# A change to a kernel

A Trainium2 kernel in raw Bass. Each change is traced through the code before it is run; then its result is given, and at the end why.

## The inputs

From the reference program:

~~~python
D_MODEL = 1024
BATCH = 1
SEQ = 256
DEPTH = 1
CHUNK = 64
MIX_WIDTH = D_MODEL
HGRN_WIDTH = MIX_WIDTH // 2
HGRN_HEAD_DIM = 128
HGRN_HEADS = HGRN_WIDTH // HGRN_HEAD_DIM
POOL_WIDTH = MIX_WIDTH - HGRN_WIDTH
POOL_WINDOWS = (2, 4, 8, 16)
N_POOL_GROUPS = len(POOL_WINDOWS)
POOL_GW = POOL_WIDTH // N_POOL_GROUPS
IN_COLS = 4 * HGRN_WIDTH + POOL_WIDTH
N_EXPERTS = 32
TOP_K = 4
D_FF = D_MODEL
SWIGLU_LIMIT = 7.0
SWIGLU_ALPHA = 1.702
EXPERT_BLOCK = 256
NORM_EPS = 1e-6
kernel_name = 'hybrid_hgrn2_pool_moe'
_drawn_inputs = setup_inputs
def setup_inputs(seed: int = 0) -> dict:
    key = jax.random.key(seed)
    ks = jax.random.split(key, 20)
    def nrm(k, shape, scale):
        return jax.random.normal(k, shape, jnp.float32) * scale
    return {
        'x': nrm(ks[0], (BATCH, SEQ, D_MODEL), 1.0),
        'norm1_g': 1.0 + nrm(ks[1], (DEPTH, D_MODEL), 0.02),
        'w_in': nrm(ks[2], (DEPTH, D_MODEL, IN_COLS), D_MODEL ** -0.5),
        'hgrn_lb': nrm(ks[3], (DEPTH + 1, HGRN_WIDTH), 0.5),
        'hgrn_norm_g': 1.0 + nrm(ks[4], (DEPTH, HGRN_HEAD_DIM), 0.02),
        'pool_w': nrm(ks[5], (DEPTH, N_POOL_GROUPS, POOL_GW, POOL_GW), POOL_GW ** -0.5),
        'pool_scale': 1.0 + nrm(ks[6], (DEPTH, POOL_WIDTH), 0.02),
        'w_out': nrm(ks[7], (DEPTH, MIX_WIDTH, D_MODEL), MIX_WIDTH ** -0.5),
        'norm2_g': 1.0 + nrm(ks[8], (DEPTH, D_MODEL), 0.02),
        'router_w': nrm(ks[9], (DEPTH, D_MODEL, N_EXPERTS), D_MODEL ** -0.5),
        'router_b': nrm(ks[10], (DEPTH, N_EXPERTS), 0.01),
        'w_gate': nrm(ks[11], (DEPTH, N_EXPERTS, D_MODEL, D_FF), D_MODEL ** -0.5),
        'b_gate': nrm(ks[12], (DEPTH, N_EXPERTS, D_FF), 0.01),
        'w_up': nrm(ks[13], (DEPTH, N_EXPERTS, D_MODEL, D_FF), D_MODEL ** -0.5),
        'b_up': nrm(ks[14], (DEPTH, N_EXPERTS, D_FF), 0.01),
        'w_down': nrm(ks[15], (DEPTH, N_EXPERTS, D_FF, D_MODEL), D_FF ** -0.5),
        'b_down': nrm(ks[16], (DEPTH, N_EXPERTS, D_MODEL), 0.01),
        'norm_f_g': 1.0 + nrm(ks[17], (D_MODEL,), 0.02),
    }
def setup_inputs(seed=0):
    import zlib
    import numpy as np
    out = dict(_drawn_inputs(seed))
    spreads = {}
    factors = {'b_gate': 8.0, 'b_up': 21.642, 'b_down': 8.0, 'norm_f_g': 8.307}
    for name, (base, spread) in spreads.items():
        noise = np.random.default_rng([zlib.crc32(name.encode()), seed]).standard_normal(out[name].shape)
        drawn = base * np.exp(spread * noise) if base else spread * noise
        out[name] = __import__('jax').numpy.asarray(drawn.astype(out[name].dtype))
    for name, factor in factors.items():
        out[name] = (out[name] * factor).astype(out[name].dtype)
    return out
~~~

## The kernel

This version passes the check below. Parts that the changes do not touch are left out, as marked.

~~~python
from contextlib import ExitStack
import numpy as np
import concourse.bass as bass
from concourse import mybir
ALU = mybir.AluOpType
ACT = mybir.ActivationFunctionType
AX = mybir.AxisListType
F32 = mybir.dt.float32
I32 = mybir.dt.int32
U32 = mybir.dt.uint32
P = 128
D = 1024
SEQ = 256
T = SEQ // P
KC = D // P
HALF = 512
NH = D // HALF
HEADS = 4
CHUNK = 64
LEVELS = (128, 64, 32, 16, 8, 4, 2, 1)
SMALL = 32
WINDOWS = (2, 4, 8, 16)
E = 32
TOPK = 4
SLOTS = 64
PASSES = SEQ // SLOTS
PAIRS = E // 2
BODIES = PAIRS // 2
ROWS = 2
RING = 16
QUARTERS = KC // ROWS
CPP = 3 * QUARTERS * 2
FRONT = 14
AHEAD = 1
LIMIT = 7.0
ALPHA = 1.702
EPS = 1e-6
TAB = PASSES * E + 2
def layer_constants():
    t = np.arange(P)
    parts = {
        "ident": np.eye(P),
        "before": (t[:, None] < t[None, :]) * 1.0,
        "ones": np.ones((P, P)),
        "slot": np.tile(np.arange(SLOTS), (P, 1)),
        "expert": np.tile(np.arange(E), (P, 1)),
    }
    s, u = t[:, None] % SMALL, np.arange(SMALL)[None, :]
    masks = [(s // h % 2 == 0) & (u // h == s // h + 1) for h in LEVELS if h < SMALL] + [s == u]
    parts["masks"] = np.concatenate(masks, 1)
    w = max(WINDOWS)
    parts["thrice"] = (t[:, None] % E == np.arange(E)[None, :]) * 1.0
    parts["short"] = np.tile(np.concatenate([n / np.minimum(np.arange(1, w + 1), n) for n in WINDOWS]), (P, 1))
    at, cols = {}, 0
    for k, a in parts.items():
        at[k] = (cols, a.shape[1])
        cols += a.shape[1]
    return np.concatenate([a.astype(np.float32) for a in parts.values()], 1), at
def hybrid_hgrn2_pool_moe(nc, A, out):
    _, const_at = layer_constants()
# ... lines 61 to 64 left out
    with ExitStack() as ctx:
        sems = {}
        def sem(name):
            if name not in sems:
                sems[name] = ctx.enter_context(nc.semaphore(name))
            return sems[name]
        def sb(name, shape, dt=F32):
            return ctx.enter_context(nc.sbuf_tensor(name, shape, dt))
        bank = [ctx.enter_context(nc.psum_tensor(f"bank{i}", [P, HALF], F32)) for i in range(8)]
# ... lines 74 to 76 left out
        consts = sb("consts", [P, sum(n for _, n in const_at.values())])
        work = sb("work", [P, 13056])
        which_rows = sb("which", [3 * E, 2, P])
        at = [0]
        def view(n):
            at[0] += n
            return work[:, at[0] - n:at[0]]
        hT = view(KC * SEQ).rearrange("p (c t) -> p c t", c=KC)
        vv = view(T * HALF).rearrange("p (t n) -> p t n", t=T)
        scT = view(HEADS * T * P).rearrange("p (a t) -> p a t", t=P)
        scX = view(HEADS * P).rearrange("p (h t) -> p h t", t=P)
        fs = view(HEADS * SEQ)
        ks = view(HEADS * SEQ)
        bs = view(HEADS * SEQ)
        qs = view(HEADS * SEQ)
        lv = [view(HEADS * SEQ) for _ in range(4)]
        gg = fs.rearrange("p (t n) -> p t n", t=T)
        picked = work[:, 2048 + 1024 + 1024 + 512 + 1024:][:, 0:6 * 256].rearrange("p (l x) -> p l x", l=6)
        ob = qs.rearrange("p (t n) -> p t n", t=T)
        osq = lv[0].rearrange("p (t n) -> p t n", t=T)
        sigg = lv[1].rearrange("p (t n) -> p t n", t=T)
        ocT = work[:, at[0] - 2048:at[0]].rearrange("p (c t) -> p c t", c=KC)
        uu = hn[:, 0, :].rearrange("p (g t) -> p g t", g=HEADS)
        cs = hn[:, 1, :].rearrange("p (g t) -> p g t", g=HEADS)
        at[0] = 0
        xsT = [view(KC * P).rearrange("p (c s) -> p c s", c=KC) for _ in range(2)]
        bias = view(D)
        at[0] = 2048 + 4096
        gt, sg, up, yy, spare = (view(D) for _ in range(5))
        actT = view(D).rearrange("p (c s) -> p c s", c=KC)
        gtT = view(T * P)
        pick = view(T * P).rearrange("p (t s) -> p t s", t=T)
        pickg = view(T * P).rearrange("p (t s) -> p t s", t=T)
        assert at[0] <= 13056
        which = which_rows[:]
        def small(name, n, dt=F32):
            return sb(name, [P, n], dt)
        g1, g2 = small("g1", KC), small("g2", KC)
        lbr = sb("lbr", [P, 2, HEADS])
        lb, oml = small("lb", HEADS), small("oml", HEADS)
        pool_w = sb("pool_w_sb", [P, HEADS, P])
        pool_s, hnorm = small("pool_s", HEADS), small("hnorm", 1)
        router = sb("router", [P, KC, E])
        rbias = small("rbias", E)
        ss, ms, rstd, expo = small("ss", 8), small("ms", 8), small("rstd", 8), small("expo", 8)
        expo2 = small("expo2", 8)
        ssb, rstdb, rstdc = small("ssb", 4), small("rstdb", 2), small("rstdc", 2)
        ssc, msb, msc = small("ssc", 4), small("msb", 2), small("msc", 2)
        two = small("two", HEADS)
        logits = sb("logits", [P, T, E])
        top = sb("top", [P, T, 8])
        topi = sb("topi", [P, T, 8], U32)
        ntop, psum_, rps = small("ntop", T), small("psum_", T), small("rps", T)
        prob = sb("prob", [P, T, TOPK])
        hit = sb("hit", [P, T * TOPK, E])
        hitg = sb("hitg", [P, T * TOPK, E])
        chosen = sb("chosen", [P, T, E])
        posn = sb("posn", [P, T, E])
        table = sb("table", [P, 2 * T, TAB])
        cur = sb("cur", [P, 2 * T, 2])
        most = small("most", 1)
        flag = sb("flag", [P, 1], I32)
        def const(name):
            a, n = const_at[name]
            return consts[:, a:a + n]
        ident, before, ones, thrice = const("ident"), const("before"), const("ones"), const("thrice")
        slot_no, expert_no = const("slot"), const("expert")
        masks = const("masks").rearrange("p (l t) -> p l t", t=SMALL)
        short = const("short").rearrange("p (g t) -> p g t", g=len(WINDOWS))
        landed = [sem(f"landed{s}") for s in range(RING)]
        ring_read = sem("ring_read")
        def slot_of(i, j):
            return (FRONT + CPP * i + j) % RING
        def landed_at(n, i, j):
            turns = (FRONT + CPP * i + j) // RING + (slot_of(i, j) >= FRONT)
            return 16 * turns + n * (16 * 2 * CPP // RING)
        BACK = FRONT - RING + 1
        aside = ((19, (gt, sg)), (21, (up, yy)), (26, (actT.rearrange("p c s -> p (c s)"),
                                                       xsT[1].rearrange("p c s -> p (c s)"))),
                 (33, (work[:, 3072:4096], work[:, 4096:5120])), (40, (work[:, 5120:6144], spare)))
        def chunk(pair, j):
            w = A[("w_gate", "w_up", "w_down")[j // (2 * QUARTERS)]]
            c = ROWS * (j % (2 * QUARTERS) // 2)
            return w[0, pair * 2 + j % 2].rearrange("(c p) n -> p c n", p=P)[:, c:c + ROWS, :]
        def load_aside(eng, k):
            j, rows = aside[k]
            for c in range(ROWS):
                eng.dma_start(rows[c], chunk(j // CPP, j % CPP)[:, c, :]).then_inc(sem(f"aside_in{k}"), 16)
        def from_aside(eng, k):
            j, rows = aside[k]
            eng.wait_ge(sem(f"aside_in{k}"), 16 * ROWS)
            eng.wait_ge(ring_read, AHEAD + j + BACK)
            for c in range(ROWS):
                ins = eng.tensor_copy(ring[:, slot_of(0, j), c], rows[c])
            ins.then_inc(landed[slot_of(0, j)], 16)
        def aside_used(eng, k):
            j = aside[k][0]
            eng.wait_ge(landed[slot_of(0, j)], landed_at(0, 0, j))
        def w_out_half(s):
            return ring[:, 2 * s:2 * s + 2].rearrange("p s c n -> p (s c) n")
        def front_block(s):
            return ring[:, 2 * s:2 * s + 2].rearrange("p s c n -> p (s c n)").rearrange("p (c n) -> p c n", c=KC)
        def overflowed(eng):
            eng.wait_ge(sem("flag_ready"), 1)
            return eng.value_load(flag[0:1, 0:1], min_val=0, max_val=1)
        def product_done(eng, name, b, s):
            if b == 0:
                eng.wait_ge(sem(name), 1)
            else:
                eng.wait_ge(ring_read, AHEAD + 2 * s + 2)
        def lvl(b, half):
            return b.rearrange("p (n two h) -> p n two h", two=2, h=half)
        block = ctx.enter_context(nc.Block())
        @block.sync
        def _(sp):
            for t in range(T):
                sp.dma_start(x[:, t, :], x_dram[:, t, :]).then_inc(sem(f"x_in{t}"), 16)
            for s, col in enumerate((1, 0, 2, 4, 3)):
                if s:
                    sp.dma_start(front_block(s), w_in[:, :, col * HALF:(col + 1) * HALF]).then_inc(sem(f"front_in{s}"), 16)
                    continue
                for h in range(2):
                    r = slice(h * HALF // 2, (h + 1) * HALF // 2)
                    sp.dma_start(front_block(s)[:, :, r],
                                 w_in[:, :, col * HALF:(col + 1) * HALF][:, :, r]).then_inc(sem(f"front_in0_{h}"), 16)
            for s, h in ((5, 1), (6, 0)):
                sp.dma_start(w_out_half(s), w_out[:, 4 * h:4 * h + 4, :]).then_inc(sem(f"front_in{s}"), 16)
            first = [j for j, _ in aside]
            for j in range(2 * CPP):
                if j not in first:
                    if j + BACK > 0:
                        sp.wait_ge(ring_read, AHEAD + j + BACK)
                    sp.dma_start(ring[:, slot_of(0, j)], chunk(j // CPP, j % CPP)).then_inc(landed[slot_of(0, j)], 16)
            def load(n, i, pair):
                p = n * 2 + i
                for j in range(CPP):
                    w = A[("w_gate", "w_up", "w_down")[j // (2 * QUARTERS)]]
                    c = ROWS * (j % (2 * QUARTERS) // 2)
                    e = sp.snap(pair * 2 + j % 2)
                    src = w[0, e].rearrange("(c p) n -> p c n", p=P)[:, c:c + ROWS, :]
                    sp.wait_ge(ring_read, AHEAD + p * CPP + j + BACK)
                    sp.dma_start(ring[:, slot_of(i, j)], src).then_inc(landed[slot_of(i, j)], 16)
            with sp.Fori(1, BODIES) as n:
# ... lines 220 to 227 left out
            for t in range(T):
                for nh in range(NH):
                    r = slice(nh * HALF, (nh + 1) * HALF)
                    sp.wait_ge(sem("out_ready"), T * t + nh + 1)
                    sp.dma_start(out_dram[:, t, r], x[:, t, r]).then_inc(sem("out_sent"), 16)
            sp.wait_ge(sem("out_sent"), 16 * T * NH)
        @block.gpsimd
        def _(pool):
# ... lines 236 to 242 left out
            def rsqrt(o, i, n, name):
                for t in range(T):
                    pool.wait_ge(sem(f"{name}_mean"), t + 1)
                    pool.tensor_tensor(o[:, n * t:n * (t + 1)], i[:, n * t:n * (t + 1)], expo[:, 0:n],
                                       ALU.pow).then_inc(sem(f"{name}_rstd"), 1)
# ... lines 248 to 254 left out
        def _(act):
            def dma(dst, src, name):
                act.dma_start(dst, src, allow_slow_non_contiguous=True).then_inc(sem(name), 16)
            act.wait_ge(sem("expo_set"), 1)
            act.activation(expo2[:], expo[:], ACT.Square).then_inc(sem("squared"), 1)
# ... lines 260 to 275 left out
            for b in range(2):
                product_done(act, "f_done", b, 0)
                act.activation(fs[:, b * HALF:(b + 1) * HALF], bank[4 + b][:], ACT.Sigmoid).then_inc(sem("f_sig"), 1)
            act.wait_ge(sem("k_ready"), 1)
            act.activation(fs, fs, ACT.Ln).then_inc(sem("logf_ready"), 1)
            for b in range(2):
                product_done(act, "q_done", b, 1)
                act.activation(lv[0][:, b * HALF:(b + 1) * HALF], bank[6 + b][:], ACT.Sigmoid).then_inc(sem("q_sig"), 1)
            def level_exp(n):
                act.wait_ge(sem("diff_ready"), n + 1)
                act.activation(lv[n % 4], lv[n % 4], ACT.Exp).then_inc(sem("decay_ready"), 1)
# ... lines 287 to 325 left out
            for q in range(T * NH):
# ... lines 327 to 330 left out
                if q % NH:
                    t = q // NH
                    act.wait_ge(sem("norm2_rstd"), t + 1)
                    act.activation(hn[:, t, :], x[:, t, :], ACT.Copy, scale=rstdb[:, t:t + 1]).then_inc(sem("rows_ready"), 1)
            for t in range(T):
                act.wait_ge(sem("top_ready"), t + 1)
# ... lines 337 to 343 left out
            def pair_steps(n, i, pair):
# ... lines 345 to 355 left out
                act.wait_ge(sem("half_done"), p * 3 + 3)
                act.copy(yy[:, 0:HALF], bank[4][:]).then_inc(sem("y0_ready"), 1)
            over = overflowed(act)
            with act.Fori(0, BODIES) as n:
# ... lines 360 to 367 left out
            for q in range(T * NH):
                act.wait_ge(sem("added"), AHEAD + PAIRS * 4 - T * NH + q + 1)
                t, r = q % T, slice(q // T * HALF, (q // T + 1) * HALF)
                act.activation((gt, sg)[t][:, r], x[:, t, r], ACT.Square,
                               accum_out=ssc[:, NH * t + q // T:NH * t + q // T + 1]).then_inc(sem("normf_sum"), 1)
        @block.tensor
        def _(pe):
            def mm(o, l, r, first, last):
                return pe.matmul(o, l, r, start=first, stop=last)
            def turn(rows, t, h, b0, name):
                for c in range(4):
                    ins = pe.transpose(bank[b0 + 2 * t + h][:, c * P:(c + 1) * P],
                                       rows[:, t, (4 * h + c) * P:(4 * h + c + 1) * P], ident)
                    if c == 2 and b0 == 0 and t == 0 and h == 0:
                        ins.then_inc(ring_read, AHEAD)
                ins.then_inc(sem(name), 1)
            def keep_clock(n, b, operand):
                for _ in range(n):
                    mm(bank[b][:, 0:P], operand, operand, True, True)
# ... lines 387 to 389 left out
            for h in range(2):
                for t in range(T):
                    pe.wait_ge(sem("hn_ready"), t + 1)
                    turn(hn, t, h, 0, "hT_done")
            def columns_first(s, b0, name, between=None):
                w = front_block(s)
                if s:
                    pe.wait_ge(sem(f"front_in{s}"), 16)
                for m in range(HEADS):
# ... lines 399 to 402 left out
                    for c in range(KC):
                        if s == 0 and m == 0 and c % 4 == 0:
                            pe.wait_ge(sem("hT_ready"), 2 + 2 * (c // 4))
                        if c == KC - 1 and m == HEADS - 1:
                            ins.then_inc(ring_read, 1)
                        ins = mm(bank[b0 + m // 2][:, m % 2 * SEQ:(m % 2 + 1) * SEQ], w[:, c, m * P:(m + 1) * P],
                                 hT[:, c, :], c == 0, c == KC - 1)
                    if m % 2:
                        ins.then_inc(ring_read if m == HEADS - 1 else sem(name), 1)
            def tokens_first(s, name):
                w = front_block(s)
                pe.wait_ge(sem(f"front_in{s}"), 16)
                for t in range(T):
                    for c in range(KC):
                        if c == KC - 1 and t == T - 1:
                            ins.then_inc(ring_read, 1)
                        ins = mm(bank[t][:], hT[:, c, t * P:(t + 1) * P], w[:, c, :], c == 0, c == KC - 1)
                    ins.then_inc(ring_read if t == T - 1 else sem(name), 1)
            def score(n):
                half = LEVELS[n] if n < len(LEVELS) else 0
# ... lines 423 to 428 left out
                for h in range(HEADS):
                    if half == 128:
                        ins = mm(bank[4][:, h * P:(h + 1) * P], keys[:, h, 0:P], queries[:, h, P:2 * P], True, True)
                        continue
                    for t in range(T):
                        a = h * T + t
                        if half == 64:
                            ins = mm(bank[5][0:64, a * 64:(a + 1) * 64], keys[:, h, t * P:t * P + 64],
                                     queries[:, h, t * P + 64:t * P + 128], True, True)
                        elif half == 32:
                            for b in range(2):
                                o = t * P + 64 * b
                                ins = mm(bank[6][64 * b:64 * b + 32, a * 32:(a + 1) * 32], keys[:, h, o:o + 32],
                                         queries[:, h, o + 32:o + 64], True, True)
                        else:
                            bk, c0 = {3: (7, 0), 4: (7, 256), 5: (4, 0), 6: (4, 256), 7: (5, 0), 8: (5, 256)}[n]
                            for b in range(4):
                                o = t * P + 32 * b
                                ins = mm(bank[bk][32 * b:32 * b + 32, c0 + a * 32:c0 + (a + 1) * 32],
                                         keys[:, h, o:o + 32], queries[:, h, o:o + 32], True, True)
                ins.then_inc(sem("scored"), 1)
            columns_first(0, 4, "f_done")
            columns_first(1, 6, "q_done")
            tokens_first(2, "v_done")
            for n in range(3):
                score(n)
            columns_first(3, 2, "u_done", lambda: score(3))
            score(4)
            pe.wait_ge(sem("coarse_ready"), 4)
            for n in range(5, 9):
                score(n)
            pe.wait_ge(sem("v_ready"), 2)
            tokens_first(4, "g_done")
            pe.wait_ge(sem("rest_in"), 96)
            pe.wait_ge(sem("consts_in"), 16)
            for g in range(HEADS):
                pe.wait_ge(sem("pool_in"), g + 1)
                pe.wait_ge(sem("u_ready"), 2)
                ins = mm(bank[2 + g // 2][:, g % 2 * SEQ:(g % 2 + 1) * SEQ], pool_w[:, g, :], uu[:, g, :], True, True)
                if g % 2:
                    ins.then_inc(sem("pool_done"), 1)
            pe.wait_ge(sem("diag_ready"), 4)
            for t in range(T):
                for h in range(HEADS):
                    o = bank[6 + t][:, h * P:(h + 1) * P]
                    v_h = [vv[:, u, h * P:(h + 1) * P] for u in range(T)]
                    ins = mm(o, scT[:, h * T + t, :], v_h[t], True, t == 0)
                    if t:
                        ins = mm(o, scX[:, h, :], v_h[0], False, True)
                ins.then_inc(sem("o_done"), 1)
            def w_out_rows(t, nh, s):
                rows, c0 = w_out_half(s), 4 if s == 5 else 0
                for c in range(4):
                    if t == T - 1 and nh == NH - 1 and c == 3:
                        ins.then_inc(ring_read, 1)
                    ins = mm(bank[2 * t + nh][:], ocT[:, c0 + c, t * P:(t + 1) * P],
                             rows[:, c, nh * HALF:(nh + 1) * HALF], s == 5 and c == 0, s == 6 and c == 3)
                return ins
            pe.wait_ge(sem("front_in5"), 16)
            pe.wait_ge(sem("gg_ready"), 2)
            for nh in range(NH):
                pe.wait_ge(sem("pooled_ready"), 4)
                w_out_rows(0, nh, 5)
            for t in range(T):
                pe.wait_ge(sem("o_ready"), t + 1)
                for h in range(HEADS):
                    ins = pe.transpose(bank[4 + h // 2][:, h % 2 * SEQ + t * P:h % 2 * SEQ + (t + 1) * P],
                                       ob[:, t, h * P:(h + 1) * P], ident)
                    if t and h % 2:
                        ins.then_inc(sem("oT_done"), 1)
            for nh in range(NH):
                ins = w_out_rows(1, nh, 5)
            ins.then_inc(ring_read, 1)
            pe.wait_ge(sem("front_in6"), 16)
            pe.wait_ge(sem("heads_ready"), HEADS)
            for nh in range(NH):
                w_out_rows(0, nh, 6).then_inc(sem("proj_done"), 1)
            w_out_rows(1, 0, 6).then_inc(sem("proj_done"), 1)
            def bias_rows(i, m, b0, halves=range(NH)):
                for nh in halves:
                    mm(bank[b0 + nh][:], which[m * E:(m + 1) * E, i, :],
                       bias[m * E:(m + 1) * E, nh * HALF:(nh + 1) * HALF], True, False)
            def route(t, chunks=range(KC)):
                for c in chunks:
                    if c % 4 == 0:
                        pe.wait_ge(sem("hT2_ready"), 2 * t + c // 4 + 1)
                    ins = mm(bank[2 + t][:, 0:E], hT[:, c, t * P:(t + 1) * P], router[:, c, :], c == 0, c == KC - 1)
                if chunks[-1] == KC - 1:
                    ins.then_inc(sem("logits_done"), 1)
            for q in range(3):
                pe.wait_ge(sem("mixed"), q + 1)
                turn(x, q // 2, q % 2, 4, "hT2_done")
            route(0)
            w_out_rows(1, 1, 6).then_inc(ring_read, 1)
            pe.wait_ge(sem("which_ready"), 1)
            pe.wait_ge(sem("bias_in"), 48)
            bias_rows(0, 0, 0, (0,))
            pe.wait_ge(sem("mixed"), 4)
            turn(x, 1, 1, 4, "hT2_done")
            bias_rows(0, 0, 0, (1,))
            route(1)
            pe.wait_ge(sem("chosen_ready"), 1)
            mm(bank[4][:, 0:E], before, chosen[:, 0, :], True, True)
            mm(bank[4][:, E:2 * E], ones, chosen[:, 0, :], True, False)
            keep_clock(6, 6, ones)
            pe.wait_ge(sem("chosen_ready"), 2)
            mm(bank[4][:, E:2 * E], before, chosen[:, 1, :], False, True).then_inc(sem("pos_done"), 1)
            mm(bank[5][:, 0:E], ones, chosen[:, 0, :], True, False)
            mm(bank[5][:, 0:E], ones, chosen[:, 1, :], False, True).then_inc(sem("count_done"), 1)
            keep_clock(2, 6, ones)
            def gather():
                for c in range(KC):
                    for t in range(T):
                        ins = mm(bank[6 + c // 4][:, c % 4 * P:(c % 4 + 1) * P], hn[:, t, c * P:(c + 1) * P],
                                 pick[:, t, :], t == 0, t == T - 1)
                    if c % 4 == 3:
                        ins.then_inc(sem("gathered"), 1)
            pe.wait_ge(sem("pick_ready"), 1)
            pe.wait_ge(sem("rows_ready"), 2)
            gather()
            def product(n, i, m, b0, lhs, operand, mid=None):
                if m:
                    bias_rows(i, m, b0)
                for k in range(QUARTERS):
                    j = 2 * QUARTERS * m + 2 * k
                    for e in range(2):
                        pe.wait_ge(landed[slot_of(i, j + e)], landed_at(n, i, j + e))
                    if k % 2 == 0:
                        operand(k // 2)
                    if k == 2 and mid:
                        mid()
                    for nh in range(NH):
                        for c in range(ROWS * k, ROWS * (k + 1)):
                            for e in range(2):
                                r = slice(e * SLOTS, (e + 1) * SLOTS)
                                ins = mm(bank[b0 + nh][r, :], lhs[:, c, r],
                                         ring[:, slot_of(i, j + e), c % ROWS, nh * HALF:(nh + 1) * HALF],
                                         False, c == KC - 1)
                                if c % ROWS == ROWS - 1 and nh == NH - 1:
                                    ins.then_inc(ring_read, 1)
                        if k == QUARTERS - 1 and nh == 0:
                            ins.then_inc(sem("half_done"), 1)
            def pair_steps(n, i, pair):
                p = n * 2 + i
                product(n, i, 0, 0, xsT[i], lambda h: pe.wait_ge(sem("xs_ready"), p * 2 + h + 1))
                def gates_turned():
                    pe.wait_ge(sem("gt_ready"), p * 2 + 2)
                    pe.wait_ge(sem("pickg_ready"), p + 1)
                    for t in range(T):
                        ins = pe.transpose(bank[0][:, t * P:(t + 1) * P], pickg[:, t, :], ident)
                    ins.then_inc(sem("gtT_done"), 1)
                pe.wait_ge(sem("up_read"), AHEAD + p * 2)
                product(n, i, 1, 2, xsT[i], lambda h: None, gates_turned)
                pe.wait_ge(sem("pick_ready"), p + 2)
                pe.wait_ge(sem("added"), AHEAD + p * 4)
                gather()
                pe.wait_ge(sem("gtT_ready"), p + 1)
                for h in range(2):
# ... lines 587 to 590 left out
                    ins.then_inc(sem("actT_done"), 1)
                product(n, i, 2, 4, actT, lambda h: pe.wait_ge(sem("actT_ready"), p * 2 + h + 1),
                        lambda: bias_rows(1 - i, 0, 0))
                pe.wait_ge(sem("xs_ready"), p * 2 + 4)
                for nh in range(NH):
                    pe.wait_ge(sem(f"y{nh}_ready"), p + 1)
                    for t in range(T):
                        mm(bank[6 - 2 * nh + t][:], gtT[:, t * P:(t + 1) * P], yy[:, nh * HALF:(nh + 1) * HALF],
                           True, True).then_inc(sem("combined"), 1)
            with pe.Fori(0, BODIES) as n:
                for i in range(2):
# ... lines 602 to 609 left out
            for nh in range(NH):
                mm(bank[2 + nh][:], ones[3 * E:3 * E + 1, :], bias[3 * E:3 * E + 1, nh * HALF:(nh + 1) * HALF],
                   True, True).then_inc(sem("normf_wide"), 1)
        @block.vector
        def _(dve):
            steps = [0]
            def seq(ins):
                steps[0] += 1
                ins.then_inc(sem("dve_step"), 1)
                dve.wait_ge(sem("dve_step"), steps[0])
            def ahead(ins, name):
                ins.then_inc(sem(name), AHEAD)
                dve.wait_ge(sem(name), AHEAD)
            def mean(o, i, scale, name):
                dve.tensor_scalar(o, i, scale, EPS, ALU.mult, ALU.add).then_inc(sem(name), 1)
# ... lines 625 to 627 left out
            for t in range(T):
                dve.wait_ge(sem("norm1_rstd"), t + 1)
                dve.tensor_scalar(hn[:, t, :], x[:, t, :], rstd[:, t:t + 1], None, ALU.mult).then_inc(sem("hn_ready"), 1)
            def from_turned(t, h, b0, g, done, count, name):
                dve.wait_ge(sem(done), count)
                dve.tensor_tensor(hT[:, 4 * h:4 * h + 4, t * P:(t + 1) * P],
                                  bank[b0 + 2 * t + h][:].rearrange("p (c t) -> p c t", c=4),
                                  g[:, 4 * h:4 * h + 4].unsqueeze(2).broadcast_to([P, 4, P]),
                                  ALU.mult).then_inc(sem(name), 1)
# ... lines 637 to 661 left out
            def wide(a):
                return a.broadcast_to([P, HEADS, CHUNK])
# ... lines 664 to 684 left out
                def finish(n):
                    half = LEVELS[n]
                    dve.wait_ge(sem("decay_ready"), n + 1)
                    ml, kl, ql = lvl(lv[n % 4], half), lvl(ks, half), lvl(qs, half)
                    dve.tensor_tensor(ml[:, :, 0, :], ml[:, :, 0, :], kl[:, :, 0, :], ALU.mult)
                    dve.tensor_tensor(ml[:, :, 1, :], ml[:, :, 1, :], ql[:, :, 1, :], ALU.mult).then_inc(sem("level_ready"), 1)
# ... lines 691 to 693 left out
            dve.wait_ge(sem("consts_in"), 16)
            seq(dve.memset(fs[:, 0:SEQ], 1.0))
            for g in range(HEADS):
                dve.wait_ge(sem("u_ready"), g // 2 + 1)
                ins = dve.tensor_tensor_scan(cs[:, g, :], fs[:, 0:SEQ], uu[:, g, :], 0.0, ALU.mult, ALU.add)
            seq(ins)
            for g, w in enumerate(WINDOWS):
                ins = dve.scalar_tensor_tensor(uu[:, g, w:], cs[:, g, 0:SEQ - w], 1.0 / w, uu[:, g, w:], ALU.mult, ALU.add)
            seq(ins)
            seq(dve.tensor_tensor(cs[:, :, 0:short.shape[2]], cs[:, :, 0:short.shape[2]], short, ALU.mult))
            for g, w in enumerate(WINDOWS):
                dve.scalar_tensor_tensor(uu[:, g, :], cs[:, g, :], 1.0 / w, uu[:, g, :], ALU.mult,
                                         ALU.subtract).then_inc(sem("pool_in"), 1)
            dve.wait_ge(sem("scored"), 9)
            for l, (bk, c0) in enumerate(((7, 0), (7, 256), (4, 0), (4, 256), (5, 0), (5, 256))):
                ins = dve.tensor_tensor(picked[:, l, :].rearrange("p (a t) -> p a t", a=8),
                                        bank[bk][:, c0:c0 + 256].rearrange("p (a t) -> p a t", a=8),
                                        masks[:, l, :].unsqueeze(1).broadcast_to([P, 8, SMALL]), ALU.mult)
            seq(ins)
            fine = lv[0][:, 0:256]
            seq(dve.tensor_reduce(fine, picked.rearrange("p l x -> p x l"), AX.X, ALU.add))
            for b in range(4):
                r = slice(32 * b, 32 * b + 32)
                dve.tensor_copy(scT[r, :, r], fine[r, :].rearrange("p (a t) -> p a t", a=8)).then_inc(sem("diag_ready"), 1)
            for t in range(T):
                dve.wait_ge(sem("g_sig"), t + 1)
                dve.tensor_tensor(gg[:, t, :], bank[t][:], sigg[:, t, :], ALU.mult).then_inc(sem("gg_ready"), 1)
            for t in range(T):
                dve.wait_ge(sem("o_squares"), t + 1)
                seq(dve.tensor_reduce(ss[:, 4 * t:4 * t + 4], osq[:, t, :].rearrange("p (h v) -> p h v", h=HEADS), AX.X, ALU.add))
                mean(ms[:, 4 * t:4 * t + 4], ss[:, 4 * t:4 * t + 4], 1.0 / P, "head_mean")
            dve.wait_ge(sem("gg_ready"), 2)
            for t in range(T):
                dve.wait_ge(sem("head_rstd"), t + 1)
                o3 = ob[:, t, :].rearrange("p (h v) -> p h v", h=HEADS)
                seq(dve.tensor_tensor(o3, bank[6 + t][:].rearrange("p (h v) -> p h v", h=HEADS),
                                      rstd[:, 4 * t:4 * t + 4].unsqueeze(2).broadcast_to([P, HEADS, P]), ALU.mult))
                dve.tensor_tensor(ob[:, t, :], ob[:, t, :], gg[:, t, :], ALU.mult).then_inc(sem("o_ready"), 1)
            def add_mixed(t, nh):
                r = slice(nh * HALF, (nh + 1) * HALF)
                if t and nh:
                    dve.wait_ge(ring_read, AHEAD + FRONT)
                else:
                    dve.wait_ge(sem("proj_done"), 2 * t + nh + 1)
                dve.tensor_tensor(x[:, t, r], bank[2 * t + nh][:], x[:, t, r], ALU.add).then_inc(sem("mixed"), 1)
            def mean_of_halves(o, i, t, name, sums):
                dve.wait_ge(sem(f"{name}_sum"), sums)
                seq(dve.tensor_tensor(i[:, 2 * t:2 * t + 1], i[:, 2 * t:2 * t + 1], i[:, 2 * t + 1:2 * t + 2], ALU.add))
                mean(o[:, t:t + 1], i[:, 2 * t:2 * t + 1], 1.0 / D, f"{name}_mean")
            def choose_experts(t):
                dve.wait_ge(sem("logits_done"), t + 1)
                dve.wait_ge(sem("norm2_rstd"), t + 1)
                seq(dve.scalar_tensor_tensor(logits[:, t, :], bank[2 + t][:, 0:E], rstdb[:, t:t + 1], rbias[:],
                                             ALU.mult, ALU.add))
                seq(dve.max(top[:, t, :], logits[:, t, :]))
                seq(dve.max_index(topi[:, t, :], top[:, t, :], logits[:, t, :]))
                h = hit[:, t * TOPK:(t + 1) * TOPK, :]
                seq(dve.tensor_tensor(h, expert_no.unsqueeze(1).broadcast_to([P, TOPK, E]),
                                      topi[:, t, 0:TOPK].unsqueeze(2).broadcast_to([P, TOPK, E]),
                                      ALU.is_equal))
                dve.tensor_reduce(chosen[:, t, :], h.rearrange("p k e -> p e k"), AX.X, ALU.add).then_inc(sem("chosen_ready"), 1)
                dve.tensor_scalar(ntop[:, t:t + 1], top[:, t, 0:1], -1.0, None, ALU.mult).then_inc(sem("top_ready"), 1)
            def place_tokens():
                dve.wait_ge(sem("pos_done"), 1)
                dve.wait_ge(sem("chosen_ready"), 2)
                seq(dve.scalar_tensor_tensor(posn[:], bank[4][:, 0:2 * E].rearrange("p (t e) -> p t e", t=T), 1.0,
                                             chosen[:], ALU.add, ALU.mult))
                seq(dve.tensor_scalar(table[:, 0:T, 0:E], posn[:], -1.0, None, ALU.add))
                pick_slots(0, table[:, 0, 0:2])
                pick_slots(1, table[:, 1, 0:2]).then_inc(sem("pick_ready"), 1)
            def pick_slots(t, pos):
                return dve.tensor_tensor(pick[:, t, :].rearrange("p (e s) -> p e s", e=2),
                                         slot_no.unsqueeze(1).broadcast_to([P, 2, SLOTS]),
                                         pos.unsqueeze(2).broadcast_to([P, 2, SLOTS]), ALU.is_equal)
            def pick_rows(i, first):
                return dve.tensor_copy(which[:, i, :].rearrange("q (e s) -> q e s", e=2),
                                       thrice[0:3 * E, bass.ds(first, 2)].unsqueeze(2).broadcast_to([3 * E, 2, SLOTS]))
            def pick_gates(pos, gates):
                for t in range(T):
                    for e in range(2):
                        b = dve.tensor_scalar(pickg[:, t, e * SLOTS:(e + 1) * SLOTS], slot_no, pos[:, t, e:e + 1],
                                              gates[:, t, e:e + 1], ALU.is_equal, ALU.mult)
                b.then_inc(sem("pickg_ready"), 1)
            dve.wait_ge(sem("rest_in"), 96)
            dve.wait_ge(sem("table_set"), 1)
            dve.wait_ge(sem("consts_in"), 16)
            pick_rows(0, 0).then_inc(sem("which_ready"), 1)
            for nh in range(NH):
                add_mixed(0, nh)
            mean_of_halves(msb, ssb, 0, "norm2", NH)
            add_mixed(1, 0)
            for h in range(2):
                from_turned(0, h, 4, g2, "hT2_done", h + 1, "hT2_ready")
            from_turned(1, 0, 4, g2, "hT2_done", 3, "hT2_ready")
            choose_experts(0)
            add_mixed(1, 1)
            from_turned(1, 1, 4, g2, "hT2_done", 4, "hT2_ready")
            mean_of_halves(msb, ssb, 1, "norm2", 2 * NH)
            choose_experts(1)
            place_tokens()
            dve.wait_ge(sem("prob_ready"), 2)
            seq(dve.reciprocal(rps[:], psum_[:]))
            ahead(dve.tensor_tensor(prob[:], prob[:], rps[:].unsqueeze(2).broadcast_to([P, T, TOPK]), ALU.mult), "gated")
            ahead(dve.tensor_tensor(hitg[:], hit[:],
                                    prob[:].rearrange("p t k -> p (t k)").unsqueeze(2).broadcast_to([P, T * TOPK, E]),
                                    ALU.mult), "combined")
            dve.tensor_reduce(table[:, T:2 * T, 0:E], hitg[:].rearrange("p (t k) e -> p t e k", t=T), AX.X,
                              ALU.add).then_inc(sem("gate_ready"), 1)
            def choose(p, i, pair):
                dve.tensor_copy(cur[:], table[:, :, bass.ds(p * 2 + 2, 2)]).then_inc(sem("cur_ready"), 1)
                dve.wait_ge(sem("cur_ready"), p + 1)
                pick_rows(1 - i, dve.snap((pair + 1) % PAIRS * 2))
                for t in range(T):
                    a = pick_slots(t, cur[:, t, :])
                a.then_inc(sem("pick_ready"), 1)
                pick_gates(cur[:, 0:T, :], cur[:, T:2 * T, :])
            def gathered_rows(buf, count):
                for h in range(2):
                    dve.wait_ge(sem("gathered"), count + h + 1)
                    dve.tensor_tensor(buf[:, 4 * h:4 * h + 4, :], bank[6 + h][:].rearrange("p (c s) -> p c s", c=4),
                                      g2[:, 4 * h:4 * h + 4].unsqueeze(2).broadcast_to([P, 4, P]),
                                      ALU.mult).then_inc(sem("xs_ready"), 1)
            gathered_rows(xsT[0], 0)
            dve.wait_ge(sem("gate_ready"), 1)
            pick_gates(table[:, 0:T, 0:2], table[:, T:2 * T, 0:2])
            for c in range(1, PASSES):
                ins = dve.tensor_scalar(table[:, 0:T, c * E:(c + 1) * E], posn[:], -1.0 - c * SLOTS, None, ALU.add)
            ahead(ins, "added")
            dve.wait_ge(sem("gates_ready"), PASSES - 1)
            dve.wait_ge(sem("count_done"), 1)
            ahead(dve.tensor_reduce(most[:], bank[5][:, 0:E], AX.X, ALU.max), "up_read")
            dve.tensor_scalar(flag[:], most[:], float(SLOTS), None, ALU.is_gt).then_inc(sem("flag_ready"), 1)
            from_aside(dve, 0)
            def pair_steps(n, i, pair):
# ... lines 828 to 830 left out
                for h in range(2):
                    if h:
                        dve.wait_ge(ring_read, first + CPP // 3)
                    else:
                        dve.wait_ge(sem("half_done"), p * 3 + 1)
                    dve.tensor_scalar(gt[:, h * HALF:(h + 1) * HALF], bank[h][:], LIMIT, None, ALU.min)\
                       .then_inc(sem("gt_ready"), 1)
                dve.wait_ge(sem("sg_ready"), p + 1)
# ... lines 839 to 843 left out
                for h in range(2):
                    if h:
                        dve.wait_ge(ring_read, first + 2 * CPP // 3)
                    else:
                        dve.wait_ge(sem("half_done"), p * 3 + 2)
                    dve.tensor_scalar(up[:, h * HALF:(h + 1) * HALF], bank[2 + h][:], LIMIT, -LIMIT, ALU.min,
                                      ALU.max).then_inc(sem("up_read"), 1)
                dve.wait_ge(sem("gated"), AHEAD + p + 1)
                for h in range(2):
                    dve.wait_ge(sem("up_read"), AHEAD + p * 2 + h + 1)
                    r = slice(h * HALF, (h + 1) * HALF)
                    dve.scalar_tensor_tensor(up[:, r], up[:, r], 1.0, gt[:, r], ALU.add, ALU.mult).then_inc(sem("act_ready"), 1)
                aside_used(dve, 2)
                gathered_rows(xsT[1 - i], p * 2 + 2)
                dve.wait_ge(ring_read, first + CPP)
                dve.wait_ge(sem("combined"), AHEAD + p * 4)
                dve.tensor_copy(yy[:, HALF:D], bank[5][:]).then_inc(sem("y1_ready"), 1)
                dve.wait_ge(sem("added"), AHEAD + p * 4)
                for nh in range(NH):
# ... lines 863 to 886 left out
_INS = ["x", "norm1_g", "w_in", "hgrn_lb", "hgrn_norm_g", "pool_w", "pool_scale", "w_out", "norm2_g", "router_w",
        "router_b", "w_gate", "b_gate", "w_up", "b_up", "w_down", "b_down", "norm_f_g"]
def kernel(**inputs):
# ... lines 890 to 896 left out
    for name, a in arrays.items():
        args[name[3:]] = nc.dram_tensor(name, a.shape, mybir.dt.from_np(a.dtype), kind="ExternalInput").ap()
    out = nc.dram_tensor("out", (1, SEQ, D), F32, kind="ExternalOutput").ap()
# ... lines 900 to 903 left out
~~~

## The check

Each version is built for the chip and then run in the instruction-level simulator with its race detector on. The run must end, and the outputs must be finite and agree with the reference within bounds. A version can fail by a data race, a semaphore race, a deadlock, NaN or inf, wrong values, a read of memory that it has not written, or a refusal by the build. The simulator fills memory that was never written with NaN and refuses most reads of bytes that still belong to an earlier tile. The race detector takes semaphore waits and drains, with what follows from them, as order. Queue order serves between TensorE's matmuls and transposes, except in the row-tile case below; on another engine it does not order a compute instruction's write after an earlier compute instruction's read, whatever the distance. It also counts as data races, when nothing orders them, two engines on one PSUM bank and 32-partition quadrant, reads included; two matmuls from different row tiles of one tiling mode into one bank and quadrant; and two Pool instructions in which different Q7 cores both read or both write the same 16 partitions, the cores being counted from each operand's start partition. A wait on an engine's compute instruction covers its earlier compute instructions. Most reads of SBUF or PSUM bytes last written under another tensor's name are refused, padding included.

## Change 1, to the kernel above

~~~diff
--- before.py
+++ after.py
@@ -107,6 +107,7 @@
         gtT = view(T * P)
         pick = view(T * P).rearrange("p (t s) -> p t s", t=T)
         pickg = view(T * P).rearrange("p (t s) -> p t s", t=T)
+        parts = work[:, 5120:5120 + T * P].rearrange("p (t s) -> p t s", t=T)
         assert at[0] <= 13056
         which = which_rows[:]
         def small(name, n, dt=F32):
@@ -476,11 +477,13 @@
                     if t:
                         ins = mm(o, scX[:, h, :], v_h[0], False, True)
                 ins.then_inc(sem("o_done"), 1)
-            def w_out_rows(t, nh, s):
+            def w_out_rows(t, nh, s, between=None):
                 rows, c0 = w_out_half(s), 4 if s == 5 else 0
                 for c in range(4):
                     if t == T - 1 and nh == NH - 1 and c == 3:
                         ins.then_inc(ring_read, 1)
+                    if c == 1 and between:
+                        between()
                     ins = mm(bank[2 * t + nh][:], ocT[:, c0 + c, t * P:(t + 1) * P],
                              rows[:, c, nh * HALF:(nh + 1) * HALF], s == 5 and c == 0, s == 6 and c == 3)
                 return ins
@@ -508,18 +511,26 @@
                 for nh in halves:
                     mm(bank[b0 + nh][:], which[m * E:(m + 1) * E, i, :],
                        bias[m * E:(m + 1) * E, nh * HALF:(nh + 1) * HALF], True, False)
-            def route(t, chunks=range(KC)):
-                for c in chunks:
+            def route(t):
+                for c in range(KC):
                     if c % 4 == 0:
                         pe.wait_ge(sem("hT2_ready"), 2 * t + c // 4 + 1)
-                    ins = mm(bank[2 + t][:, 0:E], hT[:, c, t * P:(t + 1) * P], router[:, c, :], c == 0, c == KC - 1)
-                if chunks[-1] == KC - 1:
-                    ins.then_inc(sem("logits_done"), 1)
+                    g = c % 4
+                    ins = mm(bank[2 + t][g * E:(g + 1) * E, 0:P], router[:, c, :], hT[:, c, t * P:(t + 1) * P],
+                             c < 4, c >= 4)
+                ins.then_inc(sem("parts_done"), 1)
+            def turn_logits(t):
+                pe.wait_ge(sem("parts_ready"), t + 1)
+                mm(bank[2 + t][:, P:P + E], parts[:, t, :], thrice, True, True).then_inc(sem("logits_done"), 1)
+            def bias_rows(i, m, b0, halves=range(NH)):
+                for nh in halves:
+                    mm(bank[b0 + nh][:], which[m * E:(m + 1) * E, i, :],
+                       bias[m * E:(m + 1) * E, nh * HALF:(nh + 1) * HALF], True, False)
             for q in range(3):
                 pe.wait_ge(sem("mixed"), q + 1)
                 turn(x, q // 2, q % 2, 4, "hT2_done")
             route(0)
-            w_out_rows(1, 1, 6).then_inc(ring_read, 1)
+            w_out_rows(1, 1, 6, lambda: turn_logits(0)).then_inc(ring_read, 1)
             pe.wait_ge(sem("which_ready"), 1)
             pe.wait_ge(sem("bias_in"), 48)
             bias_rows(0, 0, 0, (0,))
@@ -527,6 +538,8 @@
             turn(x, 1, 1, 4, "hT2_done")
             bias_rows(0, 0, 0, (1,))
             route(1)
+            keep_clock(1, 6, ones)
+            turn_logits(1)
             pe.wait_ge(sem("chosen_ready"), 1)
             mm(bank[4][:, 0:E], before, chosen[:, 0, :], True, True)
             mm(bank[4][:, E:2 * E], ones, chosen[:, 0, :], True, False)
@@ -740,10 +753,13 @@
                 dve.wait_ge(sem(f"{name}_sum"), sums)
                 seq(dve.tensor_tensor(i[:, 2 * t:2 * t + 1], i[:, 2 * t:2 * t + 1], i[:, 2 * t + 1:2 * t + 2], ALU.add))
                 mean(o[:, t:t + 1], i[:, 2 * t:2 * t + 1], 1.0 / D, f"{name}_mean")
+            def logit_parts(t):
+                dve.wait_ge(sem("parts_done"), t + 1)
+                dve.tensor_copy(parts[:, t, :], bank[2 + t][:, 0:P]).then_inc(sem("parts_ready"), 1)
             def choose_experts(t):
                 dve.wait_ge(sem("logits_done"), t + 1)
                 dve.wait_ge(sem("norm2_rstd"), t + 1)
-                seq(dve.scalar_tensor_tensor(logits[:, t, :], bank[2 + t][:, 0:E], rstdb[:, t:t + 1], rbias[:],
+                seq(dve.scalar_tensor_tensor(logits[:, t, :], bank[2 + t][:, P:P + E], rstdb[:, t:t + 1], rbias[:],
                                              ALU.mult, ALU.add))
                 seq(dve.max(top[:, t, :], logits[:, t, :]))
                 seq(dve.max_index(topi[:, t, :], top[:, t, :], logits[:, t, :]))
@@ -785,10 +801,12 @@
             for h in range(2):
                 from_turned(0, h, 4, g2, "hT2_done", h + 1, "hT2_ready")
             from_turned(1, 0, 4, g2, "hT2_done", 3, "hT2_ready")
+            logit_parts(0)
             choose_experts(0)
             add_mixed(1, 1)
             from_turned(1, 1, 4, g2, "hT2_done", 4, "hT2_ready")
             mean_of_halves(msb, ssb, 1, "norm2", 2 * NH)
+            logit_parts(1)
             choose_experts(1)
             place_tokens()
             dve.wait_ge(sem("prob_ready"), 2)
~~~

### Trace

1. The diff, hunk by hunk.
 - `parts` is a new view, `work[:, 5120:5376]`.
 - `w_out_rows` gains `between`, called at c == 1.
 - `route` writes `bank[2 + t][g*E:(g+1)*E, 0:P]` and increments `parts_done`. `turn_logits` writes columns 128:160 of that bank and increments `logits_done`. `bias_rows` is defined a second time.
 - `turn_logits(0)` runs inside `w_out_rows(1, 1, 6)`. `keep_clock(1, 6, ones)` and `turn_logits(1)` follow `route(1)`.
 - `logit_parts` copies PSUM to `parts` and increments `parts_ready`. `choose_experts` reads columns 128:160.
 - `logit_parts(t)` is called before each `choose_experts(t)`.

2. Shapes in `route`. The stationary operand `router[:, c, :]` is 128 by 32 and the moving operand `hT[:, c, t*P:(t+1)*P]` is 128 by 128. The output is therefore 32 partitions by 128 columns, at partitions 0, 32, 64 and 96. Every matmul has K = 128, so all share one row tile. `score` already places K = 128, M = 32 outputs at `32 * b` up to 96, so the operands are legal.

3. Do the flags keep the four sums apart? c = 0..3 starts groups 0..3, and c = 4..7 accumulates into the same groups. The PSUM page of the Trainium skill states that a starting matmul clears the bits of the bank only in the quadrants it writes. The start at c = 1 (partitions 32-63) leaves the bits of partitions 0-31 set, so c = 4 adds to c = 0. At c = 7, group 3 holds chunks 3 and 7. All 128 partitions by 128 columns are written before the copy.

4. Arithmetic of `turn_logits`. The stationary `parts[:, t, :]` has rows g*32+e and columns for tokens. `thrice` is defined over all 128 rows as `t % E == e`. The product at (token, e) sums the four parts: eight chunks in all, the old logits in another rounding order. It starts a group with True over 32 columns, after the copy has read columns 0:128. `thrice` lies in `consts`, for which PE waited `consts_in` 16. Router and bias scaling stay in `choose_experts`.

5. First trip, in order. PE issues three `turn` calls under `mixed` 1..3, then `route(0)`, which waits `hT2_ready` 1 and 2. `mixed` 3 means that `add_mixed(1, 0)` has read bank 2. After chunk 0 of `w_out_rows(1, 1, 6)`, PE waits `parts_ready` 1. DVE passes `from_turned(1, 0)` on `hT2_done` 3, then waits `parts_done` 1, copies and increments. It next waits `logits_done` 1, which `turn_logits(0)` supplies. No cycle is present.

6. Does inserting a matmul inside `w_out_rows(1, 1, 6)` disturb its sum or its count? That sum is in bank 3 and the inserted matmul goes to bank 2. `between()` does not assign `ins`, so at c == 3 the early `ring_read` increment still lands on chunk 2's matmul and the caller's on chunk 3's. That is two increments, as before; `add_mixed(1, 1)` still waits 15.

7. Second trip. PE waits `mixed` 4, so bank 3 has been read by `add_mixed(1, 1)`. `route(1)` waits `hT2_ready` 3 and 4 and writes bank 3. `keep_clock` writes bank 6, last read by `from_turned(1, 0)`, whose third `hT2_ready` increment PE has just awaited. `turn_logits(1)` waits `parts_ready` 2; DVE gets there after `from_turned(1, 1)` and `mean_of_halves`, which needs `norm2_sum` 4 from ACT and nothing from the new code. The chain ends.

8. Bank conflicts. While DVE copies bank 2, PE is at bank 3's chunk 0 or waiting. While `choose_experts(0)` reads bank 2, PE works in banks 3, 0, 7 and 3 again. While DVE reads bank 3 for t = 1, PE uses bank 6, then bank 4 after `chosen_ready` 1. `bank[2:4]` is next written by `product` m = 1, behind `up_read`, which DVE increments much later. No pair shares a bank.

9. Earlier owners of columns 5120:5376. The first layout runs hT 0, vv 2048, scT 3072, scX 4096, fs 4608, ks 5632. The bytes are the first half of `gg[:, 1, :]`. DVE last reads them in the multiply that raises `o_ready` to 2. DVE queue order would not protect the new write. However, PE waits `o_ready` 2, later raises `parts_done`, and DVE waits for that, so a semaphore chain covers it. `picked` starts at 5632. The tensor name stays `work`, and `parts` is written before PE reads it.

10. Later owner: `aside` entry 4, `(40, (work[:, 5120:6144], spare))`, names the same bytes. Can its DMA land while `parts` is live? The lines that call `load_aside` are left out and cannot be guessed. Its other row, `spare`, is columns 10240:11264, which covers `ocT` from 10752 (chunks 0 and 1). PE reads those until chunk 1 of `w_out_rows(1, 1, 6)`, which follows `turn_logits(0)`, so a guard covering that row is late enough for t = 0 if both rows share it.

11. That leaves `parts[:, 1, :]`. Entry 2 writes `xsT[1]`, columns 1024:2048, which is `hT` chunks 4..7; these are read until `route(1)` ends. Before the change a correct guard for entry 2 waited for `logits_done` 2 or something after it, and the diff does not touch that guard. `logits_done` 2 now comes after `turn_logits(1)` has read `parts`, so entry 4 loaded in list order behind such a guard is safe. A guard of only `mixed` 4 for entry 4 would race with the t = 1 copy. The printed lines do not show which holds. The sum of delayed increments moves waits on `logits_done` later, never earlier.

12. Remaining places. The second `bias_rows` is identical to the first. No caller passes `chunks` any longer. `logits_done` still totals 2, and `parts_done` and `parts_ready` each have one incrementing engine. `parts` stays within `work`, so no space grows.

13. Weighing. Every printed chain closes: flags by quadrant, banks by the `mixed` and `hT2_ready` waits, and the old owner by `o_ready`. The riskiest new access is the copy into `parts[:, 1, :]` against the DMA of entry 4. It is closed if that DMA stands behind `logits_done` 2, which `turn_logits(1)` now raises after its read. A data race is the only failure left open; the forecast is a pass.

Verdict before the run: it passes the check (chance of passing: 69 in 100).

### Result

The version passed the check.

## Why change 1 passed

A near version deadlocked:

~~~text
DeadlockException: Deadlock detected!
simulate(): machine quiescent with 31 timeline(s) still parked — deadlock:
  core 0 I-1563: parked on SemWait { wait: SyncWait { sync_type: semaphore, id: 211, ant_name: Some("parts_ready"), wait_mode: sem_ge_imm, wait_value: Some(1), wait_reg: None }, receive_overhead_ns: 29 }
  core 0 I-2604: parked on SemWait { wait: SyncWait { sync_type: semaphore, id: 225, ant_name: Some("parts_done"), wait_mode: sem_ge_imm, wait_value: Some(1), wait_reg: None }, receive_overhead_ns: 7 }
[cut]
~~~

From that version to this one:

~~~diff
--- before.py
+++ after.py
@@ -527,11 +527,4 @@
                     mm(bank[b0 + nh][:], which[m * E:(m + 1) * E, i, :],
                        bias[m * E:(m + 1) * E, nh * HALF:(nh + 1) * HALF], True, False)
-            def route(t, chunks=range(KC)):
-                for c in chunks:
-                    if c % 4 == 0:
-                        pe.wait_ge(sem("hT2_ready"), 2 * t + c // 4 + 1)
-                    ins = mm(bank[2 + t][:, 0:E], hT[:, c, t * P:(t + 1) * P], router[:, c, :], c == 0, c == KC - 1)
-                if chunks[-1] == KC - 1:
-                    ins.then_inc(sem("logits_done"), 1)
             for q in range(3):
                 pe.wait_ge(sem("mixed"), q + 1)
~~~

The new handshake is a chain of three links. PE's `route(t)` must raise `parts_done`. DVE's `logit_parts(t)` waits for it, copies, and raises `parts_ready`. PE's `turn_logits(t)` waits for that and raises `logits_done`, for which `choose_experts(t)` waits. The first link is `ins.then_inc(sem("parts_done"), 1)`, and it holds only if the name `route` is bound to the new function when `route(0)` is called.

The near version kept the old `def route(t, chunks=range(KC))` below the new one. Python's later definition replaces the earlier, so both calls ran the old body: columns `0:E`, an increment of `logits_done`, none of `parts_done`. Its message shows I-2604 parked on `parts_done` at 1, likely DVE in `logit_parts(0)`, and I-1563 on `parts_ready` at 1, likely PE in `turn_logits(0)`. No printed line then raises `parts_done`.

Here the old definition is gone. The duplicate `bias_rows` is harmless because its body is the same. The rule, that the last definition of a name wins, comes from the code's language; the message confirms the two waits. The quadrant flags hold by the PSUM page of the Trainium skill: a starting matmul clears bits only in the quadrants it writes.

On a chip. No chip run of this version is shown, and a pass in the simulator leaves that open.

The trace in hindsight. The forecast was right. Step 5 decided it by following `parts_done`, `parts_ready` and `logits_done` in order; step 12 checked the duplicate `bias_rows`, though no step asked which definition of `route` is bound at the call.

Step 8 is false in "PE works in banks 3, 0, 7 and 3 again": PE waits `mixed` 4 before it writes bank 7, and `add_mixed(1, 1)`, which raises it, follows that read on DVE, so during the read PE reaches only banks 3 and 0. Its later writes go to banks 7, 1 and 3; the step also left out bank 1, which `bias_rows(0, 0, 0, (1,))` writes. Bank 2 is absent throughout, so its finding stands.

Steps 10 and 11 rested on left-out lines for the guards of the `aside` loads, and step 11 guessed at the one for entry 2. The pass settles that no race on `parts[:, 1, :]` was reported; which wait protects it is still not printed. Step 7's claim about ACT also rested partly on left-out lines.

To carry over. When a change rewrites a nested helper and adds a semaphore handshake to it, check that no later `def` of the same name in that scope replaces it before the call, and that the bound body raises each semaphore that is awaited.
